# A change to a kernel

A Trainium2 kernel in raw Bass for eight cores. Each change is traced through the code before it is run; then its result is given, and at the end why.

## The inputs

From the reference program:

~~~python
D_MODEL = 1024
BATCH = 8
SEQ = 4096
DEPTH = 1
D_FF = 2816
D_A = D_MODEL
D_B = D_MODEL
GROUP = 128
CONV_A = 31
CONV_B = 3
EPS = 1e-6
SPLITS = (D_A, 2 * D_A, 2 * D_A + D_B, 2 * D_A + 2 * D_B, 2 * D_A + 3 * D_B, 2 * D_A + 3 * D_B + D_MODEL)
D_IN = 2 * D_A + 3 * D_B + 2 * D_MODEL
kernel_name = "macaron_gated_conformer_shortconv_hybrid"
def setup_inputs(seed: int = 0) -> dict:
    key = jax.random.key(seed)
    ks = jax.random.split(key, 24)
    f32 = jnp.float32
    def nrm(k, shape, fan_in):
        return jax.random.normal(k, shape, f32) * (fan_in ** -0.5)
    def gain(k, shape):
        return 1.0 + 0.01 * jax.random.normal(k, shape, f32)
    L = DEPTH
    return {
        "x": jax.random.normal(ks[0], (BATCH, SEQ, D_MODEL), f32),
        "ffn1_norm": gain(ks[1], (L, D_MODEL)),
        "ffn1_w_gate": nrm(ks[2], (L, D_MODEL, D_FF), D_MODEL),
        "ffn1_w_up": nrm(ks[3], (L, D_MODEL, D_FF), D_MODEL),
        "ffn1_w_down": nrm(ks[4], (L, D_FF, D_MODEL), D_FF),
        "mix_norm": gain(ks[5], (L, D_MODEL)),
        "w_in": nrm(ks[6], (L, D_MODEL, D_IN), D_MODEL),
        "a_dw_w": nrm(ks[7], (L, CONV_A, D_A), CONV_A),
        "a_dw_b": 0.01 * jax.random.normal(ks[8], (L, D_A), f32),
        "a_ln_g": gain(ks[9], (L, D_A)),
        "a_ln_b": 0.01 * jax.random.normal(ks[10], (L, D_A), f32),
        "a_w_out": nrm(ks[11], (L, D_A, D_MODEL), D_A),
        "b_conv_w": nrm(ks[12], (L, CONV_B, D_B), CONV_B),
        "b_w_out": nrm(ks[13], (L, D_B, D_MODEL), D_B),
        "w_o": nrm(ks[14], (L, D_MODEL, D_MODEL), D_MODEL),
        "ffn2_norm": gain(ks[15], (L, D_MODEL)),
        "ffn2_w_gate": nrm(ks[16], (L, D_MODEL, D_FF), D_MODEL),
        "ffn2_w_up": nrm(ks[17], (L, D_MODEL, D_FF), D_MODEL),
        "ffn2_w_down": nrm(ks[18], (L, D_FF, D_MODEL), D_FF),
        "final_norm": gain(ks[19], (D_MODEL,)),
    }
~~~

## The kernel

This version passes the check below. Parts that the changes do not touch are left out, as marked.

~~~python
import numpy as np
import concourse.bass as bass
import concourse.mybir as mybir
from contextlib import ExitStack
from concourse.bass_utils import run_bass_kernel_spmd
F32 = mybir.dt.float32
BF16 = mybir.dt.bfloat16
ALU = mybir.AluOpType
AF = mybir.ActivationFunctionType
N_CORES = 8
D = 1024
KC = 8
SEQ = 4096
W = 1024
NB = W // 512
NT = SEQ // W
FF = 2816
FC = FF // 128
DN = 11
CA = 31
CB = 3
HA = CA - 1
HB = CB - 1
EPS = 1e-6
V_FFN1, V_MIX, V_FFN2, V_FINAL = 0, 8, 16, 24
V_ADWB, V_ALNG, V_ALNB, V_ADW = 32, 40, 48, 56
V_BCW = V_ADW + 8 * CA
NV = V_BCW + 8 * CB
RING = 6 // NB
NSLOT = 6
NFP = 5
NSTG = 8
NSQ = 2
NABUF = 2
NCX = 1
NST = 8
NWB = 6
PHASES = [[(1, 1), (2, 1)], [(3, 1, 0), (0, 2)], [(3, 1, 1), (1, 2)], [(2, 2, 0), (2, 2, 1)], [(3, 2, 0), (3, 2, 1)]]
UNITS = [(0, 1)] + [u for ph in PHASES for u in ph]
LAST = UNITS[-1]
RESIDENT = [u for u in UNITS if u[:2] in ((0, 1), (NT - 1, 2))]
HALVED = [u[0] for n, ph in enumerate(PHASES) for u in ph[:1] if u[:2] == (n - 1, 2)]
def span(a):
    if isinstance(a, tuple) and len(a) == 3:
        return a[2] * 512, a[2] * 512 + 512
    return 0, W
def tile(a):
    return a[0] if isinstance(a, tuple) else a
def merged_key(t, e):
    return (t, 0, e) if t in HALVED else t
def parts(t, which):
    return [u for u in UNITS if u[:2] == (t, which)]
KINDS = [("gu1", FC), ("dn1", DN), ("hd", 8), ("tl", 12), ("gg", 8), ("yy", 8), ("oo", 4), ("gu2", FC), ("dn2", DN)]
PID = {}
for _k, _n in KINDS:
    for _i in range(_n):
        PID[_k, _i] = len(PID)
NSLAB = len(PID)
SLABW = 16 * 128
def write_at(pid_key):
    kind, i = pid_key
    if kind in ("gu1", "dn1"):
        return i % 2
    if kind == "gu2":
        return 1 if i % 3 == 2 else 0
    if kind == "dn2":
        return i % 2
    return 1
def _blocks(w, c):
    kc = w.shape[0] // 128
    return w[:, c * 128:(c + 1) * 128].reshape(kc, 128, 128)
def pack_weights(inp):
    win = inp["w_in"][0]
    seqs = {}
    for n in "12":
        wg, wu, wd = (inp["ffn%s_w_%s" % (n, p)][0] for p in ("gate", "up", "down"))
        seqs["gu" + n] = [blk for f in range(FC) for w in (wg, wu) for blk in _blocks(w, f)]
        seqs["dn" + n] = [blk for d in range(KC) for blk in _blocks(wd, d)]
    seqs["hd"] = [blk for j in range(8) for c in (j, 8 + j) for blk in _blocks(win, c)]
    seqs["tl"] = [blk for j in range(8) for c in (32 + j, 24 + j, 16 + j) for blk in _blocks(win, c)]
    seqs["gg"] = [blk for i in range(8) for c in (40 + i, 48 + i) for blk in _blocks(win, c)]
    seqs["yy"] = [blk for i in range(8) for w in (inp["a_w_out"][0], inp["b_w_out"][0]) for blk in _blocks(w, i)]
    seqs["oo"] = [blk for i in range(8) for blk in _blocks(inp["w_o"][0], i)]
    out = np.empty((NSLAB, 128, SLABW), np.float32)
    for (kind, i), n in PID.items():
        out[n] = np.concatenate(seqs[kind][16 * i:16 * i + 16], axis=1)
    return out
def pack_vecs(inp):
    v = np.zeros((128, NV), np.float32)
    def col(a):
        return np.asarray(a, np.float32).reshape(8, 128).T
    v[:, V_FFN1:V_FFN1 + 8] = col(inp["ffn1_norm"][0])
    v[:, V_MIX:V_MIX + 8] = col(inp["mix_norm"][0])
    v[:, V_FFN2:V_FFN2 + 8] = col(inp["ffn2_norm"][0])
    v[:, V_FINAL:V_FINAL + 8] = col(inp["final_norm"])
    v[:, V_ADWB:V_ADWB + 8] = col(inp["a_dw_b"][0])
    v[:, V_ALNG:V_ALNG + 8] = col(inp["a_ln_g"][0])
    v[:, V_ALNB:V_ALNB + 8] = col(inp["a_ln_b"][0])
    adw = np.asarray(inp["a_dw_w"][0], np.float32)
    v[:, V_ADW:V_ADW + 8 * CA] = adw.reshape(CA, 8, 128).transpose(2, 1, 0).reshape(128, 8 * CA)
    bcw = np.asarray(inp["b_conv_w"][0], np.float32)
    v[:, V_BCW:V_BCW + 8 * CB] = bcw.reshape(CB, 8, 128).transpose(2, 1, 0).reshape(128, 8 * CB)
    return v
MM = 216.0 * NB
SLACK = 400.0
COST_PE = {"f": 16 * MM, "d": 22 * MM, "head": 16 * MM, "tail": 24 * MM, "g": 16 * MM, "m": 16 * MM, "o": 8 * MM,
           "xs": MM, "ds": MM, "os": MM, "lp": 8 * MM}
_TT = (W + 145) / 0.96
_ST = (W + 207) / 0.96
COST_DVE = {"f": _TT, "d": _TT, "u": _ST, "um": _ST, "fin": _ST, "head": _TT, "tail": 2 * _TT + 2 * _ST + (W / 2 + 150) / 0.96,
            "l1": 3 * _TT, "l2": W * 6.4 + _TT, "ln": 2 * _TT, "m": 3 * _TT, "o": _TT, "rx": W * 6.4, "rd": W * 6.4, "ro": W * 6.4}
def plan():
    order = []
    pe = [0.0]
    dve = [0.0]
    taps = []
    heads = []
    late = []
    ready = {"um": -1, "ln": -1}
    def cost(table, kind, a):
        c = table.get(kind, 0.0)
        return c / 2 + (80.0 if table is COST_DVE else 0.0) if c and span(a) != (0, W) else c
    def put(kind, a, b=0):
        order.append((kind, a, b))
        pe[0] += cost(COST_PE, kind, a)
        if kind in COST_DVE:
            at = pe[0] if kind in COST_PE else 0.0
            dve[0] = max(dve[0], at) + cost(COST_DVE, kind, a)
    def tap():
        t, j, k = taps.pop(0)
        order.append(("tap", t, (j, k)))
        dve[0] += _ST
    def fill(until):
        dve[0] = max(dve[0], pe[0])
        while taps and dve[0] + _ST <= until + SLACK:
            tap()
    def head():
        if heads and len(taps) <= 12:
            t, j = heads[0]
            if ready["um"] >= t and (t == 0 or ready["ln"] >= 8 * (t - 1) + j):
                heads.pop(0)
                fill(pe[0] + COST_PE["head"])
                put("head", t, j)
                taps.extend((t, j, k) for k in range(1, CA))
    def flush():
        while late and late[0][0] <= 0:
            put(*late.pop(0)[1])
    def main(kind, a, b):
        fill(pe[0] + cost(COST_PE, kind, a))
        put(kind, a, b)
        for x in late:
            x[0] -= 1
        flush()
        head()
        pe[0] = max(pe[0], dve[0] - (RING - 1) * 8 * MM)
    def unit(u, nxt, same, um_for, fin_for, merged):
        first_xs = 3 if merged is None else 11
        every = 2 if merged is None else 1
        other = nxt is not None and nxt[:2] == u[:2] and same
        for f in range(FC):
            main("f", u, f)
            if merged is not None and f < 7:
                main("o", merged, f + 1)
                late.append([2, ("os", merged, f + 1)])
                if f == 6:
                    late.append([2, ("ro", merged, 0)])
            if fin_for is not None and 1 <= f < 9:
                put("fin", fin_for, f - 1)
            if u == (1, 1) and 2 <= f < 6:
                put("um", 0, 2 * f - 4)
                put("um", 0, 2 * f - 3)
                if f == 5:
                    ready["um"] = 0
            if other and 6 <= f < 14:
                put("u", nxt, f - 6)
            if nxt is not None and nxt[1] == 1 and nxt[2:] != (1,):
                if first_xs <= f < first_xs + 8 * every and (f - first_xs) % every == 0:
                    put("xs", nxt[0], (f - first_xs) // every)
                if f == 20:
                    put("rx", nxt[0])
        for d in range(KC):
            main("d", u, d)
            late.append([1, ("ds", u, d)])
            if d == KC - 1:
                late.append([1, ("rd", u, 0)])
            if same and not other:
                put("u", nxt, d)
            elif um_for is not None and d > 0:
                put("um", um_for, d - 1)
        if u == LAST:
            for x in late:
                x[0] = 0
            flush()
            for k in range(KC):
                put("fin", u, k)
    def mixer(t, nxt, um_for, fin_for):
        fill(pe[0] + COST_PE["tail"])
        put("tail", t, 0)
        if um_for is not None:
            put("um", um_for, KC - 1)
            ready["um"] = um_for
        for x in late:
            x[0] = 0
        flush()
        norm = {"la": 0, "lp": False, "l2": False, "ln": 0}
        def norm_step(forced):
            if norm["l2"]:
                for _ in range(3):
                    if norm["ln"] < KC:
                        put("ln", t, norm["ln"])
                        ready["ln"] = 8 * t + norm["ln"]
                        norm["ln"] += 1
            elif norm["lp"]:
                put("l2", t)
                norm["l2"] = True
            elif norm["la"] == KC:
                put("lp", t, 0)
                put("lp", t, 1)
                put("l1", t)
                norm["lp"] = True
            else:
                while forced and taps:
                    tap()
                whole = taps[0][1] if taps else KC
                for _ in range(4):
                    if norm["la"] < whole:
                        put("la", t, norm["la"])
                        norm["la"] += 1
        norm_step(False)
        for j in range(1, KC):
            main("tail", t, j)
            norm_step(j >= 3)
        main("g", t, 0)
        norm_step(True)
        for i in range(1, KC):
            main("g", t, i)
            norm_step(True)
            if fin_for is not None:
# ... lines 239 to 272 left out
    fin_for = merged = None
    for p, ph in enumerate(PHASES):
        if p == 0:
            heads.extend((0, j) for j in range(KC))
# ... lines 277 to 283 left out
        if p < NT:
# ... lines 285 to 288 left out
            if p + 1 < NT:
                heads.extend((p + 1, j) for j in range(KC))
            mixer(p, PHASES[p + 1][0], p + 1 if p + 1 < NT else None, fin_for)
            fin_for = None
            merged = None if p in HALVED else p
    return order
ORDER = plan()
U_BUF = {(0, 1): 1}
for _p, _ph in enumerate(PHASES):
    for _u in _ph:
        U_BUF[_u] = (_p + 1) % 2
# ... lines 300 to 308 left out
        self.freed = []
        self.fp = {}
        self.fp_freed = []
        self.sq = {}
        self.stg = {}
        self.stg_list = []
        self.stg_prev = []
        entry, counts, owner = 0, [0] * NSTG, [None] * NSTG
        self.store = {}
        self.stat_freed = []
        self.stat = {}
        self.root = {}
        for s in ORDER:
            kind, a, b = s
            n = num[s]
            frees = {"f": [("silu", n), ("act", n)], "d": [("h", n)], "head": [("th", n), ("glu", n)],
                     "tail": [("bx", n), ("cx", n), ("bact", n)], "g": [("tha", n), ("thb", n)],
                     "m": [("t1", n), ("t2", n)], "o": [("h2", n)]}.get(kind)
            if kind == "lp" and b == 0:
                frees = [("var", n // 2 + 1)]
            if frees:
                self.group[s] = len(self.freed)
                self.freed += [(sem[k], v) for k, v in frees]
            fps = {"f": [("act", n)], "head": [("glu", n)], "tail": [("cx", n), ("bact", n)],
                   "g": [("mm", n), ("mm", n)]}.get(kind)
            if fps:
                self.fp[s] = len(self.fp_freed)
                self.fp_freed += [(sem[k], v) for k, v in fps]
            if kind in ("xs", "ds", "os"):
                self.sq[s] = len(self.sq)
            if kind in ("rx", "rd", "ro"):
                self.root[s] = len(self.root) + 1
            if kind in ("xs", "ds", "os") and b == 0 or kind == "lp" and b == 0:
                self.stat[s] = len(self.stat_freed)
                if kind == "lp":
                    self.stat_freed.append((sem["mean"], n // 2 + 1))
                else:
                    self.stat_freed.append((sem["root"], len(self.root) + 1))
            staged = kind in ("xs", "um", "fin") or kind in ("u", "d") and a not in RESIDENT or kind == "o"
            if kind in ("xs", "um") and a == 0 or kind == "fin" and a in RESIDENT:
                staged = False
            if staged:
                wide = (span(a)[1] - span(a)[0]) // 512
                if entry % NSTG + wide > NSTG:
                    entry += 1
                e = entry % NSTG
                entry += wide
                counts[e] += 16
                self.stg[s] = (e, wide, counts[e])
                self.stg_list.append(s)
                self.stg_prev.append([o for n, o in enumerate(owner[e:e + wide]) if o is not None and (n == 0 or o != owner[e])])
                for n in range(wide):
                    owner[e + n] = s
            if kind == "d" and a[:2] != (NT - 1, 2) or kind == "fin" and a != LAST or kind == "o" and tile(a) != NT - 1:
                self.store[s] = len(self.store)
        self.slabs = []
        self.slab = {}
        self.released = []
        at = {}
        self.pos = {}
        for i, s in enumerate(ORDER):
            self.pos[s] = i
        for s in ORDER:
            kind, a, b = s
            if kind in ("f", "d"):
                keys = [("gu%d" % a[1], b)] if kind == "f" else [("dn%d" % a[1], c) for c in range(22 * b // 16, (22 * b + 21) // 16 + 1)]
                own = (kind, a)
            elif kind == "head":
                keys, own = [("hd", b)], (kind, a)
            elif kind == "tail":
                keys, own = [("tl", c) for c in range(24 * b // 16, (24 * b + 23) // 16 + 1)], (kind, a)
            elif kind in ("g", "m"):
                keys, own = [("gg" if kind == "g" else "yy", b)], (kind, a)
            elif kind == "o":
                keys, own = [("oo", b // 2)], (kind, a)
            else:
                continue
            end = {"f": "up", "d": "down", "head": "av", "tail": "bb", "g": "gb", "m": "yb", "o": "out"}[kind]
            for key in keys:
                if (own, key) not in at:
                    at[own, key] = len(self.slabs)
                    self.slabs.append(key)
                    self.released.append(None)
                n = at[own, key]
                self.slab[s, key] = n
                self.released[n] = (sem[end], num[s], s)
        used, self.casts, self.backs, self.landing, self.wb = {}, [], [], [], {}
        cnt = {}
        self.wb_of = {}
        for n, key in enumerate(self.slabs):
            c = used.get(key, 0)
            used[key] = c + 1
            cast = c <= write_at(key)
            self.casts.append(cast)
            slot = (n % NSLOT, cast)
            cnt[slot] = cnt.get(slot, 0) + 16
            self.landing.append(cnt[slot])
            if c == write_at(key) and key in self.slabs[n + 1:]:
                self.wb[n] = len(self.wb)
                self.wb_of[key] = self.wb[n]
        self.load_at = {}
        for n in range(len(self.slabs)):
            i = 0 if n < NSLOT else self.pos[self.released[n - NSLOT][2]]
            self.load_at.setdefault(i, []).append(n)
        self.back_at = {}
        first = {}
        for key, n in self.slab.items():
            first.setdefault(n, self.pos[key[0]])
        for n in self.wb:
            self.back_at.setdefault(first[n], []).append(n)
        self.stage_at = {}
        at = 0
        for m, s in enumerate(self.stg_list):
            i = max([self.pos[o] + 1 for o in self.stg_prev[m]] + [self.pos[o] + 12 for o in self.sources(s)] + [0])
            at = max(at, min(i, self.pos[s]))
            self.stage_at.setdefault(at, []).append(m)
    def sources(self, s):
        kind, a, b = s
        if kind == "um" or kind == "o":
            return [("d", u, b) for u in parts(tile(a), 1)]
        if kind in ("u", "d") and a[1] == 2:
            return [("o", merged_key(a[0], e), b) for e in (a[2:] if a[0] in HALVED else (0,))]
        if kind == "fin":
            return [("d", a, b)]
        return []
SEMS = ["gate", "up", "silu", "act", "down", "h", "av", "ag", "th", "hin", "hout", "tap0", "glu", "tap", "bxp", "bcp", "bb",
        "bx", "cin", "cout", "cx", "v", "bact", "ga", "gb", "tha", "thb", "ya", "yb", "t1", "t2", "mm", "out", "h2",
        "sq", "stat", "root", "rstd", "u", "um", "fin", "la", "lp", "mean", "msq", "var", "lvar", "lroot", "lrs", "nmr", "lmul", "ladd", "aact",
        "ones", "zero", "hist", "vec", "half"]
def build():
    nc = bass.Bass("TRN2", target_bir_lowering=False)
    xT = nc.dram_tensor("xT", [NT, KC, 128, W], F32, kind="ExternalInput").ap()
    wpack = nc.dram_tensor("wpack", [NSLAB, 128, SLABW], F32, kind="ExternalInput").ap()
    vecs_d = nc.dram_tensor("vecs", [128, NV], F32, kind="ExternalInput").ap()
    outT = nc.dram_tensor("outT", [NT, KC, 128, W], F32, kind="ExternalOutput").ap()
    wbf = nc.dram_tensor("wbf", [NSLAB, 128, SLABW], BF16).ap()
    hs = nc.dram_tensor("hs", [NT, KC, 128, W], F32).ap()
    with ExitStack() as st:
        def sb(name, shape, dt):
            return st.enter_context(nc.sbuf_tensor(name, shape, dt))
        ub = [sb("ub%d" % i, [128, KC, W], BF16) for i in range(2)]
        reg = sb("reg", [128, 24, W], BF16)
        acc = sb("acc", [128, KC, W], F32)
        abuf = [sb("abuf%d" % i, [128, HA + W], F32) for i in range(NABUF)]
        cxb = [sb("cx%d" % i, [128, HB + W], F32) for i in range(NCX)]
        ahist = sb("ahist", [128, KC, HA], F32)
        bhist = sb("bhist", [128, KC, HB], F32)
        stage = sb("stg", [128, NSTG * 512], F32)
        sq = [sb("sq%d" % i, [128, W], BF16) for i in range(NSQ)]
        fp = [sb("fp%d" % i, [128, W], F32) for i in range(NFP)]
        rsX = sb("rsX", [128, W], F32)
        rsM = [sb("rsM%d" % i, [128, W], F32) for i in range(2)]
        rs2 = sb("rs2", [128, W], F32)
        vecs = sb("vecs_sb", [128, NV], F32)
        ones = sb("ones", [128, 128], BF16)
        slots = [sb("wslot%d" % i, [128, SLABW], BF16) for i in range(NSLOT)]
        ring = [st.enter_context(nc.psum_tensor("ps%d" % i, [128, W], F32)) for i in range(RING)]
        statp = [st.enter_context(nc.psum_tensor("pst%d" % i, [128, W], F32)) for i in range(2 // NB)]
        S = {k: st.enter_context(nc.semaphore("s_" + k)) for k in SEMS}
        s_load = [st.enter_context(nc.semaphore("s_load%d" % i)) for i in range(NSLOT)]
        s_cast = [st.enter_context(nc.semaphore("s_cast%d" % i)) for i in range(NSLOT)]
        s_stage = [st.enter_context(nc.semaphore("s_stage%d" % i)) for i in range(NSTG)]
        s_store = [st.enter_context(nc.semaphore("s_store%d" % i)) for i in range(NST)]
        s_out = st.enter_context(nc.semaphore("s_final"))
        s_back = [st.enter_context(nc.semaphore("s_back%d" % i)) for i in range(NWB)]
        s_x0 = [st.enter_context(nc.semaphore("s_x%d" % i)) for i in range(KC)]
        T = Tables(S)
        num = T.num
        H = W // 2
        act = [reg[:, f, :] for f in range(FC)]
        bact = [reg[:, j, :] for j in range(8)]
        aact = [reg[:, 8 + j, :] for j in range(8)]
        mm = [reg[:, 16 + j, :] for j in range(8)]
        nmr = reg[:, 16:18, :].rearrange("p a b -> p (a b)").bitcast(F32)
        lnr = reg[:, 18:20, :].rearrange("p a b -> p (a b)").bitcast(F32)
        def landed(n):
            return (s_cast if T.casts[n] else s_load)[n % NSLOT], T.landing[n]
        def stored(s):
            n = T.store[s]
            return s_store[n % NST], 16 * (n // NST + 1)
        def written(key):
            n = T.wb_of[key]
            return s_back[n % NWB], 16 * (n // NWB + 1)
        def staged(s):
            e, _, count = T.stg[s]
            return s_stage[e], count
        def chunk(s):
            e, wide, _ = T.stg[s]
            return stage[:, e * 512:(e + wide) * 512]
        def wblk(n, c):
            return slots[n % NSLOT][:, (c % 16) * 128:(c % 16 + 1) * 128]
        def col(c):
            return vecs[:, c:c + 1]
        def rs_of(s):
            kind, a, _ = s
            lo, hi = span(a)
            if kind == "rx":
                return rsX[:]
            if kind == "ro":
                return rs2[:, lo:hi]
            return (rsM[a[0] % 2] if a[1] == 1 else rs2)[:, lo:hi]
        def rs_for(s):
            kind, a, _ = s
            lo, hi = span(a)
            if kind == "um":
                return rsM[a % 2][:]
            if kind == "fin":
                return rs2[:, lo:hi]
            return (rsX if a[1] == 1 else rs2)[:, lo:hi]
        def root_for(s):
            kind, a, _ = s
            if kind == "um":
                return ("rd", parts(a, 1)[-1], 0)
            if kind == "fin":
                return ("rd", a, 0)
            return ("rx", a[0], 0) if a[1] == 1 else ("ro", merged_key(*(a + (0,))[::2]), 0)
        def scaled(s):
            kind, a, _ = s
            if kind == "rx":
                return S["u"], num["u", parts(a, 1)[-1], 7]
            if kind == "ro":
                return S["u"], num["u", parts(tile(a), 2)[-1] if tile(a) == a else (a[0], 2, a[2]), 7]
            return (S["um"], num["um", a[0], 7]) if a[1] == 1 else (S["fin"], num["fin", a, 7])
        def roots_before(s):
            found = []
            for half in range(*span(s[1]), 512):
                prev = [o for o in ORDER[:T.pos[s]] if o[0] in ("rx", "rd", "ro") and span(o[1])[0] <= half < span(o[1])[1]
                        and rs_of(o).tensor.name == rs_of(s).tensor.name]
                if prev and prev[-1] not in found:
                    found.append(prev[-1])
            return found
        def ps(g):
            return ring[g % RING]
        def strips(t):
            return [t[:, e * 512:(e + 1) * 512] for e in range(NB)]
        def tensor_program(pe):
            def block(out, lhs, rhs, first, last, a=None):
                lo, hi = span(a)
                for e in range(lo, hi, 512):
                    r = pe.matmul(out[:, e:e + 512], lhsT=lhs, rhs=rhs[:, e:e + 512], start=first, stop=last)
                return r
            def eight(out, n, base, rhs, a=None):
                for k in range(KC):
                    r = block(out, wblk(n, base + k), rhs[k], k == 0, k == KC - 1, a)
                return r
            def warm(n):
                for _ in range(n):
                    pe.matmul(ring[RING - 1][:, 0:512], lhsT=ones[:], rhs=act[0][:, 0:512], start=True, stop=True)
            pe.wait_ge(S["ones"], 1)
            pe.wait_ge(S["zero"], 1)
            warm(8)
            for s in ORDER:
                kind, a, b = s
                if kind == "f":
                    n = T.slab[s, ("gu%d" % a[1], b)]
                    u = [ub[U_BUF[a]][:, k, :] for k in range(KC)]
                    g = T.group[s]
                    pe.wait_ge(*landed(n))
                    if g >= RING:
                        pe.wait_ge(*T.freed[g - RING])
                    if b == 0:
                        for k in range(KC):
                            pe.wait_ge(S["u"], num["u", a, k])
                            r = block(ps(g), wblk(n, k), u[k], k == 0, k == KC - 1, a)
                    else:
                        r = eight(ps(g), n, 0, u, a)
                    r.then_inc(S["gate"], 1)
                    if g + 1 >= RING:
                        pe.wait_ge(*T.freed[g + 1 - RING])
                    eight(ps(g + 1), n, 8, u, a).then_inc(S["up"], 1)
                elif kind == "d":
                    g = T.group[s]
                    pe.wait_ge(*T.freed[g - RING])
                    for f in range(FC):
                        c = 22 * b + f
                        n = T.slab[s, ("dn%d" % a[1], c // 16)]
                        if f == 0 or c % 16 == 0:
                            pe.wait_ge(*landed(n))
                        if b == 0 and (f == 0 or f > 18):
                            pe.wait_ge(S["act"], num["f", a, max(f, 18)])
                        r = block(ps(g), wblk(n, c), act[f], f == 0, f == FC - 1, a)
                    r.then_inc(S["down"], 1)
                elif kind in ("xs", "ds", "os"):
                    if s in T.stat and T.stat[s]:
                        pe.wait_ge(*T.stat_freed[T.stat[s] - 1])
                    pe.wait_ge(S["sq"], T.sq[s] + 1)
                    block(statp[0], ones[:], sq[T.sq[s] % NSQ][:], b == 0, b == KC - 1, a).then_inc(S["stat"], 1)
                    if kind == "xs" and a == 0 and b % 2 == 1:
                        warm(2 if b < 7 else 10)
                elif kind == "head":
                    n = T.slab[s, ("hd", b)]
                    u = [ub[a % 2][:, k, :] for k in range(KC)]
                    g = T.group[s]
                    pe.wait_ge(*landed(n))
                    if b == 0:
                        pe.wait_ge(S["um"], num["um", a, 7])
                    pe.wait_ge(*T.freed[g - RING])
                    eight(ps(g), n, 8, u).then_inc(S["ag"], 1)
                    pe.wait_ge(*T.freed[g + 1 - RING])
                    eight(ps(g + 1), n, 0, u).then_inc(S["av"], 1)
                elif kind == "tail":
                    u = [ub[a % 2][:, k, :] for k in range(KC)]
                    g = T.group[s]
                    for part, name in enumerate(("bxp", "bcp", "bb")):
                        pe.wait_ge(*T.freed[g + part - RING])
                        for k in range(KC):
                            c = 24 * b + 8 * part + k
                            n = T.slab[s, ("tl", c // 16)]
                            if k == 0:
                                pe.wait_ge(*landed(n))
                            r = block(ps(g + part), wblk(n, c), u[k], k == 0, k == KC - 1)
                        r.then_inc(S[name], 1)
                elif kind == "lp":
                    s0 = ("lp", a, 0)
                    g = T.group[s0]
                    if b == 0:
                        pe.wait_ge(*T.freed[g - RING])
                        pe.wait_ge(*T.stat_freed[T.stat[s] - 1])
                    for j in range(4 * b, 4 * b + 4):
                        pe.wait_ge(S["la"], 2 * num["la", a, j])
                        block(statp[0], ones[:], mm[j], j == 0, j == 7)
                        r = block(ps(g), ones[:], aact[j], j == 0, j == 7)
                    r.then_inc(S["lp"], 1)
                elif kind == "g":
                    n = T.slab[s, ("gg", b)]
                    u = [ub[a % 2][:, k, :] for k in range(KC)]
                    g = T.group[s]
                    pe.wait_ge(*landed(n))
                    pe.wait_ge(*T.freed[g - RING])
                    eight(ps(g), n, 0, u).then_inc(S["ga"], 1)
                    pe.wait_ge(*T.freed[g + 1 - RING])
                    eight(ps(g + 1), n, 8, u).then_inc(S["gb"], 1)
                elif kind == "m":
                    n = T.slab[s, ("yy", b)]
                    g = T.group[s]
                    pe.wait_ge(*landed(n))
                    if b == 0:
                        pe.wait_ge(S["aact"], num["ln", a, 7])
                        pe.wait_ge(S["bact"], num["tail", a, 7])
                    pe.wait_ge(*T.freed[g - RING])
                    eight(ps(g), n, 0, aact).then_inc(S["ya"], 1)
                    pe.wait_ge(*T.freed[g + 1 - RING])
                    eight(ps(g + 1), n, 8, bact).then_inc(S["yb"], 1)
                elif kind == "o":
                    n = T.slab[s, ("oo", b // 2)]
                    g = T.group[s]
                    pe.wait_ge(*landed(n))
                    pe.wait_ge(*T.freed[g - RING])
                    for k in range(KC):
                        if b == 0 and (k == 0 or k > 5):
                            pe.wait_ge(S["mm"], num["m", tile(a), max(k, 5)])
                        r = block(ps(g), wblk(n, 8 * (b % 2) + k), mm[k], k == 0, k == KC - 1, a)
                    r.then_inc(S["out"], 1)
        def scalar_program(ac):
            ac.dma_start(out=vecs[:], in_=vecs_d).then_inc(S["vec"], 16)
            for k in (1, 3, 5, 7):
                ac.dma_start(out=acc[:, k, :], in_=xT[0, k]).then_inc(s_x0[k], 16)
            for s in ORDER:
                kind, a, b = s
                n = num[s]
                if kind in ("xs", "ds", "os"):
                    i = T.sq[s]
                    lo, hi = span(a)
                    if kind == "xs":
                        if a == 0:
                            ac.wait_ge(s_x0[b], 16)
                            src = acc[:, b, :]
                        else:
                            ac.wait_ge(*staged(s))
                            src = chunk(s)
                    elif kind == "ds":
                        d = ("d", a, b)
                        ac.wait_ge(S["h"], num[d])
                        src = acc[:, b, lo:hi] if a in RESIDENT else chunk(d)
                    else:
                        o = ("o", a, b)
                        ac.wait_ge(S["h2"], num[o])
                        src = acc[:, b, lo:hi] if tile(a) == NT - 1 else chunk(o)
                    if i >= NSQ:
                        ac.wait_ge(S["stat"], i - NSQ + 1)
                    ac.activation(out=sq[i % NSQ][:, lo:hi], in_=src, func=AF.Square).then_inc(S["sq"], 1)
                elif kind in ("rx", "rd", "ro"):
                    x = {"rx": "xs", "rd": "ds", "ro": "os"}[kind]
                    lo, hi = span(a)
                    for p in roots_before(s):
                        ac.wait_ge(*scaled(p))
                    ac.wait_ge(S["stat"], T.sq[x, a, 7] + 1)
                    ac.activation(out=rs_of(s), in_=statp[0][:, lo:hi], func=AF.Sqrt, bias=EPS, scale=1.0).then_inc(S["root"], 1)
                elif kind == "f":
                    i = T.fp[s]
                    lo, hi = span(a)
                    if i >= NFP:
                        ac.wait_ge(*T.fp_freed[i - NFP])
                    ac.wait_ge(S["gate"], n)
                    ac.activation(out=fp[i % NFP][:, lo:hi], in_=ps(T.group[s])[:, lo:hi], func=AF.Silu).then_inc(S["silu"], 1)
                elif kind == "head":
                    i = T.fp[s]
                    buf = abuf[(n - 1) % NABUF]
                    ac.wait_ge(*T.fp_freed[i - NFP])
                    ac.wait_ge(S["ag"], n)
                    ac.activation(out=fp[i % NFP][:], in_=ps(T.group[s])[:], func=AF.Tanh, scale=0.5).then_inc(S["th"], 1)
                    if n > NABUF:
                        ac.wait_ge(S["tap"], HA * (n - NABUF))
                        ac.wait_ge(S["tap0"], n - NABUF)
                    if a == 0:
                        ac.wait_ge(S["hist"], 1)
                    else:
                        ac.wait_ge(S["hout"], n - KC)
# ... lines 717 to 767 left out
        def last_unit(t):
            return PHASES[t][-1]
        def vector_program(ve):
            ve.memset(ones[:], 1.0 / D).then_inc(S["ones"], 1)
# ... lines 772 to 922 left out
        def before_unit(u, f):
            i = UNITS.index(u)
            p = [n for n, ph in enumerate(PHASES) if u == ph[0]]
            if p and p[0] > 0:
                t = p[0] - 1
                return (S["yb"], num["m", t, 7]) if f == 0 else (S["out"], num["o", merged_key(t, 1), 7])
            if i == 0 or f > 0 or UNITS[i - 1][:2] == u[:2]:
                return None
            return S["down"], num["d", UNITS[i - 1], 7]
        def u_after(u):
            i = UNITS.index(u)
            p = [n for n, ph in enumerate(PHASES) if u == ph[0]]
            if p and p[0] > 0:
                return S["gb"], num["g", p[0] - 1, 7]
            if UNITS[i - 1][:2] == u[:2]:
                return u_after(UNITS[i - 1])
            return S["up"], num["f", UNITS[i - 1], FC - 1]
        def um_after(t):
            return (0, 1) if t == 0 else PHASES[t - 1][-1]
        def gpsimd_program(po):
            for i, s in enumerate(ORDER):
# ... lines 944 to 1041 left out
~~~

## The check

Each version is built for the chip and then run in the instruction-level simulator with its race detector on. The run must end, and the outputs must be finite and agree with the reference within bounds. A version can fail by a data race, a semaphore race, a deadlock, NaN or inf, wrong values, a read of memory that it has not written, or a refusal by the build. The simulator fills memory that was never written with NaN and refuses most reads of bytes that still belong to an earlier tile. The race detector takes semaphore waits and drains, with what follows from them, as order. Queue order serves between TensorE's matmuls and transposes, except in the row-tile case below; on another engine it does not order a compute instruction's write after an earlier compute instruction's read, whatever the distance. It also counts as data races, when nothing orders them, two engines on one PSUM bank and 32-partition quadrant, reads included; two matmuls from different row tiles of one tiling mode into one bank and quadrant; and two Pool instructions in which different Q7 cores both read or both write the same 16 partitions, the cores being counted from each operand's start partition. A wait on an engine's compute instruction covers its earlier compute instructions. Most reads of SBUF or PSUM bytes last written under another tensor's name are refused, padding included.

## Change 1, to the kernel above

~~~diff
--- before.py
+++ after.py
@@ -35,7 +35,7 @@
 NCX = 1
 NST = 8
 NWB = 6
-PHASES = [[(1, 1), (2, 1)], [(3, 1, 0), (0, 2)], [(3, 1, 1), (1, 2)], [(2, 2, 0), (2, 2, 1)], [(3, 2, 0), (3, 2, 1)]]
+PHASES = [[(1, 1), (2, 1)], [(3, 1)], [(0, 2)], [(1, 2)], [(2, 2), (3, 2)]]
 UNITS = [(0, 1)] + [u for ph in PHASES for u in ph]
 LAST = UNITS[-1]
 RESIDENT = [u for u in UNITS if u[:2] in ((0, 1), (NT - 1, 2))]
@@ -506,14 +506,14 @@
                 return rsX[:]
             if kind == "ro":
                 return rs2[:, lo:hi]
-            return (rsM[a[0] % 2] if a[1] == 1 else rs2)[:, lo:hi]
+            return (rsM[a[0] % 2] if a[1] == 1 else rsX)[:, lo:hi]
         def rs_for(s):
             kind, a, _ = s
             lo, hi = span(a)
             if kind == "um":
                 return rsM[a % 2][:]
             if kind == "fin":
-                return rs2[:, lo:hi]
+                return rsX[:, lo:hi]
             return (rsX if a[1] == 1 else rs2)[:, lo:hi]
         def root_for(s):
             kind, a, _ = s
~~~

### Trace

1. Hunks, in order.
 - `PHASES` becomes five lists of whole units, with no half units. It feeds UNITS, LAST, HALVED, RESIDENT, U_BUF, ORDER and all table indices.
 - `rs_of` sends the "rd" root of second-FFN units to rsX instead of rs2.
 - `rs_for` makes "fin" read rsX.

2. Derived lists. UNITS is (0,1),(1,1),(2,1),(3,1),(0,2),(1,2),(2,2),(3,2). HALVED needs ph[0][:2]==(n-1,2): n=2 gives (0,2) against (1,2), n=3 (1,2) against (2,2), n=4 (2,2) against (3,2). It is empty, so `merged_key` returns the plain tile. RESIDENT is (0,1),(3,2) and LAST is (3,2). Every tile still has each FFN once, and `span` is always (0, W).

3. Does each second FFN follow its mixer output? `merged = None if p in HALVED else p` makes o(0) ride in (3,1), o(1) in (0,2), o(2) in (1,2), o(3) in (2,2). The u of (0,2) belongs to mixer 1, after ro(0). The u of (3,2) comes from `if same and not other: put("u", nxt, d)` in the d loop of (2,2), after ro(3) (queued at f=6). The keys agree: `merged_key(*(a + (0,))[::2])` on (3,2) gives 3. The mixer's middle is left out; the printed parts agree.

4. The ub halves. U_BUF is 1,0,1,0,1 over the phases. um(2) writes ub[0] in the d loop of (3,1), which also used ub[0]; `um_after(2)` names (3,1), whose f reads are over by then. `u_after((0,2))` is `S["gb"], num["g", 1, 7]`, the last mixer read of ub[1]. `u_after((3,2))` falls to "up" of (2,2), f 21. Each names the last reader.

5. rs2 now holds only ro results. Can ro(1), during (0,2), overwrite ro(0) too early? `roots_before` finds ro(0), and `scaled` returns u of (0,2), item 7, issued in mixer 1. For ro(2) it is u (1,2), for ro(3) u (2,2). All precede in ORDER, so no cycle. Had rd(0,2) stayed in rs2 it would have fallen between ro(1) and u(1,2); hunk 2 separates them.

6. rsX now takes rx(1), rx(2), rx(3), then rd(0,2), rd(1,2), rd(2,2), rd(3,2). rx(3) is placed in (2,1), since nxt[2:] is empty and so != (1,). For rd(0,2) the previous writer is rx(3); `scaled` waits on `num["u", parts(a, 1)[-1], 7]`, u of (3,1), two phases back. For rd(1,2) the wait is fin (0,2) item 7, for rd(3,2) fin (2,2) item 7, placed at f=8 of (3,2). The tensor-name comparison covers the new buffer, and `root_for` gives fin the key ("rd", a, 0). Writer and reader moved together.

7. Statistics in statp[0]. Could os and ds groups interleave in (2,2)? os(3,7) is late by 2 after f=6, hence out by f=8; ds starts after d=0. The xs items need nxt[1]==1, so none fall in merged units. The root count `len(self.root) + 1` therefore names the right group.

8. reg reuse. For (0,2), `before_unit` gives yb of m(1,7), then out of o(1,7). o(1,7) is issued after f=6, before act 16 to 23 replace mm. For (3,2) it is down of (2,2), 7. The caller is left out; these targets precede the writes.

9. Staging. Every entry is now wide 2, so e runs 0,2,4,6, four deep. In (0,2), d and um(3) share it; sources of um(3) are d(3,1), a phase earlier. fin(2,2,k) at f=k+1 follows its d. u and d of (3,2) use acc and need no chunk. The sync program is left out, so its exact waits stay unseen; the table places each load after its previous owner or at its user.

10. acc for tile 3. o(3,1) to o(3,7) write acc during (2,2); ln(3) reads are earlier, closed by PE's `pe.wait_ge(S["aact"], num["ln", a, 7])` before m. d(3,2) overwrites acc after u(3,2), since f waits `S["u"]` for every k.

11. Slabs. gu1 and gu2 each have 4 uses; write_at is at most 1, so casts are uses 0 or 0–1 and the write-back precedes later loads through `wb_of`. oo 0 is held across f=0 only, within six slots.

12. Forecast: a pass. The riskiest new access is rd(0,2) writing rsX after rx(3); `for p in roots_before(s): ac.wait_ge(*scaled(p))` closes it. The remaining doubt is the unseen mixer and DMA programs.

Verdict before the run: it passes the check (chance of passing: 82 in 100).

### Result

The version passed the check. It also gave the right result on a Trainium2 chip.

## Why change 1 passed

A near version deadlocked:

~~~text
DeadlockException: Deadlock detected!
simulate(): machine quiescent with 5 timeline(s) still parked — deadlock:
  Core 0: DVE waits for ACT, ACT waits for DVE.
  Core 0: DVE is stuck at I-20394 (EventSemaphore, just before kernel.py:803): s_root (Sem136) is 10 and must be >= 11. ACT I-16878 (Activation, kernel.py:696) would add 1, but comes 2 instructions after I-16876, where ACT is stuck; 5 more instructions would add to it.
[cut]
~~~

From that version to this one:

~~~diff
--- before.py
+++ after.py
@@ -507,5 +507,5 @@
             if kind == "ro":
                 return rs2[:, lo:hi]
-            return (rsM[a[0] % 2] if a[1] == 1 else rs2)[:, lo:hi]
+            return (rsM[a[0] % 2] if a[1] == 1 else rsX)[:, lo:hi]
         def rs_for(s):
             kind, a, _ = s
@@ -514,5 +514,5 @@
                 return rsM[a % 2][:]
             if kind == "fin":
-                return rs2[:, lo:hi]
+                return rsX[:, lo:hi]
             return (rsX if a[1] == 1 else rs2)[:, lo:hi]
         def root_for(s):
~~~

The place most likely to break is the hand-over of the buffer for a second-FFN root. The code's rule: before a root activation, ACT runs `for p in roots_before(s): ac.wait_ge(*scaled(p))`, so the previous root in that buffer must first have its scaling finished.

The near version kept "rd" in rs2. With the new PHASES, ro(1) is issued in (0,2), rd(0,2) in mixer 2, and u(1,2), which still needs ro(1), later in that mixer. ACT at rd(0,2) would then wait for S["u"] of (1,2) item 7, while DVE must handle rd(0,2) before that u. The message shows this circle: DVE needs `s_root` 11, and the activation that would raise it comes two instructions after ACT's stuck one. Counting one unseen rx(0) first, root 11 is likely rd(0,2).

Here `rs_of` and `rs_for` put rd and fin in rsX. rd(0,2) then follows rx(3), whose scaling u(3,1) lies in mixer 0, and rd(1,2) follows fin(0,2). rs2 passes only among ro roots, each after the earlier u.

In the passing kernel (3,1,0) and (3,1,1) put their roots in rsM, and u(0,2), rd(0,2) and fin(0,2) all came before ro(1), so rd(0,2) did not fall between ro(1) and u(1,2) and rs2 sufficed.

The trace in hindsight. Steps 5 and 6 decided it: step 5 placed an unmoved rd(0,2) "between ro(1) and u(1,2)", which is the near version's deadlock, and step 6 followed the rsX writers. Step 8 is false in "act 16 to 23": FC is 22, so act runs over indices 0 to 21 and only 16 to 21 overlap mm, whose blocks are 16 to 23; the ordering it closes stands. Step 6's list leaves out rx(0), the first root in rsX, and step 4 leaves out um(2) item 7, which `mixer` issues after its first tail; neither omission changes the order found. Steps 3, 4, 8 and 9, and the fin placement behind step 6, rested partly on left-out lines of the mixer, the phase loop and the vector, GpSimd or sync programs. The simulator pass settles those doubts for this schedule in the simulator; the separate chip run gave the right result.

To carry over. When a reordered schedule in a kernel like this lets two roots share a buffer, list that buffer's roots in issue order and check that each earlier root's last scaling comes before the next root on the engine that produces it.
